# A change to a kernel

A Trainium2 kernel in Tile. Each change is traced through the code before it is run; then its result is given, and at the end why.

## The inputs

From the reference program:

~~~python
D_MODEL = 1024
BATCH = 1
SEQ = 1024
DEPTH = 2
HEAD_DIM = 64
N_HEADS = D_MODEL // HEAD_DIM
INNER = N_HEADS * HEAD_DIM
ROT_DIM = HEAD_DIM // 4
ROPE_THETA = 500000.0
DSWA_GROUPS = ((128, 1), (512, 4), (2048, 16))
N_GROUPS = len(DSWA_GROUPS)
BLOCK = 128
N_MIXERS = 2
EPS = 1e-6
FOX_IN = 4 * INNER + N_HEADS
DSW_IN = 3 * N_GROUPS * INNER + INNER
kernel_name = "fox_dilated_swa_gated_hybrid"
_drawn_inputs = setup_inputs
def setup_inputs(seed: int = 0) -> dict:
    key = jax.random.key(seed)
    ks = jax.random.split(key, 13)
    n_fox = (DEPTH + 1) // N_MIXERS
    n_dsw = DEPTH // N_MIXERS
    f32 = jnp.float32
    x = jax.random.normal(ks[0], (BATCH, SEQ, D_MODEL), f32)
    offset = jax.random.randint(ks[1], (BATCH, 1), 0, 4096, dtype=jnp.int32)
    positions = offset + jnp.arange(SEQ, dtype=jnp.int32)[None, :]
    norm_g = 1.0 + 0.02 * jax.random.normal(ks[2], (DEPTH, D_MODEL), f32)
    fox_w_in = jax.random.normal(ks[3], (n_fox, D_MODEL, FOX_IN), f32) * D_MODEL ** -0.5
    fox_b_f = jax.random.uniform(ks[4], (n_fox, N_HEADS), f32, minval=1.0, maxval=4.0)
    fox_q_norm = 1.0 + 0.02 * jax.random.normal(ks[5], (n_fox, HEAD_DIM), f32)
    fox_k_norm = 1.0 + 0.02 * jax.random.normal(ks[6], (n_fox, HEAD_DIM), f32)
    fox_w_out = jax.random.normal(ks[7], (n_fox, INNER, D_MODEL), f32) * (2 * INNER) ** -0.5
    dsw_w_in = jax.random.normal(ks[8], (n_dsw, D_MODEL, DSW_IN), f32) * D_MODEL ** -0.5
    dsw_q_norm = 1.0 + 0.02 * jax.random.normal(ks[9], (n_dsw, N_GROUPS, HEAD_DIM), f32)
    dsw_k_norm = 1.0 + 0.02 * jax.random.normal(ks[10], (n_dsw, N_GROUPS, HEAD_DIM), f32)
    dsw_w_out = jax.random.normal(ks[11], (n_dsw, INNER, D_MODEL), f32) * (2 * INNER) ** -0.5
    return {"x": x, "positions": positions, "norm_g": norm_g,
            "fox_w_in": fox_w_in, "fox_b_f": fox_b_f, "fox_q_norm": fox_q_norm,
            "fox_k_norm": fox_k_norm, "fox_w_out": fox_w_out,
            "dsw_w_in": dsw_w_in, "dsw_q_norm": dsw_q_norm, "dsw_k_norm": dsw_k_norm,
            "dsw_w_out": dsw_w_out}
def setup_inputs(seed=0):
    import zlib
    import numpy as np
    out = dict(_drawn_inputs(seed))
    spreads = {}
    factors = {'norm_g': 8.0, 'fox_q_norm': 8.0, 'fox_k_norm': 8.0, 'dsw_q_norm': 8.0, 'dsw_k_norm': 8.0}
    for name, (base, spread) in spreads.items():
        noise = np.random.default_rng([zlib.crc32(name.encode()), seed]).standard_normal(out[name].shape)
        drawn = base * np.exp(spread * noise) if base else spread * noise
        out[name] = __import__('jax').numpy.asarray(drawn.astype(out[name].dtype))
    for name, factor in factors.items():
        out[name] = (out[name] * factor).astype(out[name].dtype)
    return out
~~~

## The kernel

This version passes the check below. Parts that the changes do not touch are left out, as marked.

~~~python
import heapq
from contextlib import ExitStack
import numpy as np
import concourse.bass as bass
import concourse.tile as tile
from concourse import mybir
from concourse.masks import make_identity
from concourse._compat import with_exitstack
F32 = mybir.dt.float32
F32R = mybir.dt.float32r
F16 = mybir.dt.float16
BF16 = mybir.dt.bfloat16
I32 = mybir.dt.int32
AF = mybir.ActivationFunctionType
ALU = mybir.AluOpType
AX = mybir.AxisListType
PSUM = bass.MemoryType.PSUM
DRAM = bass.MemoryType.DRAM
P = 128
D = 1024
S = 1024
KT = D // P
NT = S // P
NH = 16
HD = 64
NHP = NH // 2
ROT = HD // 4
NG = 3
EPS = 1e-6
THETA = 500000.0
NEG = -1.0e30
BIG = 3.0e38
CB = 2
PARTS = ((0, 384), (384, 256), (640, 384))
N2 = 2 * CB
def tile_rows(g, t):
    if g == 0:
        return slice(t * P, (t + 1) * P, 1)
    if g == 1:
        z, b = t // 2, t % 2
        return slice(z + 512 * b, z + 512 * b + 4 * 127 + 1, 4)
    return slice(t, t + 8 * 127 + 1, 8)
def tile_cols(g, t):
    if g < 2:
        return slice(t * P, (t + 1) * P, 1)
    a = 2 * P * (t % 4) + t // 4
    return slice(a, a + 2 * 127 + 1, 2)
class Flow:
    def __init__(self):
        self.now = self.seq = 0
        self.heap = []
    def at(self, slot, fn):
        heapq.heappush(self.heap, (slot, self.seq, fn))
        self.seq += 1
    def tick(self):
        self.now += 1
        while self.heap and self.heap[0][0] <= self.now:
            heapq.heappop(self.heap)[2]()
    def drain(self):
        while self.heap:
            self.tick()
@with_exitstack
def trunk(ctx, tc, ins, out, cfg):
# ... lines 64 to 70 left out
    def pool(name, bufs, space=None):
        if space is None:
            return ctx.enter_context(tc.tile_pool(name=name, bufs=bufs))
        return ctx.enter_context(tc.tile_pool(name=name, bufs=bufs, space=space))
    const = pool("const", 1)
    w_p = pool("w", 1)
    sb = pool("sb", 2)
    sm = pool("sm", 4)
# ... lines 79 to 82 left out
    flow = Flow()
    layer = {}
    def next_layer(bufs):
        if layer:
            layer["cm"].__exit__(None, None, None)
        layer["bufs"] = bufs
        layer["cm"] = tc.tile_pool(name="layer", bufs=1)
        layer["pool"] = layer["cm"].__enter__()
    def lay(shape, dtype, name, tag):
        return layer["pool"].tile(shape, dtype, name=name, tag=tag, bufs=layer["bufs"][tag])
    next_layer(cfg["l1"])
    y_d = dram.tile([S, D], F32, name="y_d")
    x1_d = dram.tile([S, D], F32, name="x1_d")
    c_d = dram.tile([NH, S], F32, name="c_d")
    gs_d = dram.tile([S, D], F32, name="gs_d")
    xn_d = dram.tile([S, D], F32, name="xn_d")
    og_d = dram.tile([2, NHP, S, 132], F32, name="og_d")
    ident = const.tile([P, P], F32, name="ident")
    make_identity(nc, ident)
    band = const.tile([P, 2 * P], F32, name="band")
    nc.gpsimd.memset(band, 0.0)
    nc.gpsimd.affine_select(band, band, [[-1, 2 * P]], ALU.is_ge, NEG, base=P, channel_multiplier=1)
    nc.gpsimd.affine_select(band, band, [[1, 2 * P]], ALU.is_ge, NEG, base=0, channel_multiplier=-1)
    tri = band[:, P:]
    ident_b = const.tile([P, P], BF16, name="ident_b")
    nc.vector.tensor_copy(ident_b, ident)
    tri_b = const.tile([P, P], BF16, name="tri_b")
    nc.vector.tensor_copy(tri_b, tri)
    par_i = sb.tile([P, P], I32, name="par_i", tag="n2k", bufs=cfg["nb"])
    nc.gpsimd.iota(par_i, [[1, P]], base=P, channel_multiplier=-1)
    nc.vector.tensor_single_scalar(par_i, par_i, 1, ALU.bitwise_and)
    par = const.tile([P, P], F32, name="par")
    nc.vector.tensor_scalar(par, par_i, NEG, None, ALU.mult)
    nc.gpsimd.affine_select(par, par, [[-1, P]], ALU.is_ge, NEG, base=0, channel_multiplier=1)
    xh = const.tile([P, KT, S], F32R, name="xh")
    xl = const.tile([P, KT, S], F32R, name="xl")
    gr = const.tile([P, 4, 2, HD], F32, name="gr")
    sg = const.tile([P, 4], F32, name="sg")
    isg = const.tile([P, 4], F32, name="isg")
    ek = const.tile([P, 4], F32, name="ek")
    iek = const.tile([P, 4], F32, name="iek")
    def pow2_floor(dst, src):
        nc.vector.tensor_single_scalar(dst.bitcast(I32), src.bitcast(I32), 0x7F800000, ALU.bitwise_and)
    def gain_tables():
        gb = lay([P, 4, 2, HD], F32, name="gb", tag="ga")
        nc.sync.dma_start(gb, gains.partition_broadcast(P))
        nc.vector.scalar_tensor_tensor(gr[:, :, 1], gb[:, :, 0], HD ** -0.5, gb[:, :, 1], ALU.mult, ALU.mult)
        nc.vector.memset(gr[:, :, 0], 1.0)
        nc.vector.tensor_reduce(ek, gb[:, :, 1, :ROT], AX.X, ALU.max, apply_absolute_value=True)
        pow2_floor(ek, ek)
        nc.vector.tensor_scalar(ek, ek, 2.0 ** -60, 2.0 ** 60, ALU.max, ALU.min)
        nc.vector.reciprocal(iek, ek)
        for g in range(1, 4):
            nc.vector.tensor_scalar(gr[:, g, 1, :ROT], gb[:, g, 0, :ROT], ek[:, g : g + 1], HD ** -0.5, ALU.mult, ALU.mult)
            nc.vector.tensor_scalar(gr[:, g, 0, :ROT], gb[:, g, 1, :ROT], iek[:, g : g + 1], None, ALU.mult)
        nc.vector.tensor_reduce(sg, gr[:, :, 1], AX.X, ALU.max, apply_absolute_value=True)
        pow2_floor(sg, sg)
        nc.vector.tensor_scalar(sg, sg, 2.0 ** -8, 2.0 ** 12, ALU.max, ALU.min)
        nc.vector.reciprocal(isg, sg)
        for g in range(4):
            nc.vector.tensor_scalar(gr[:, g, 1], gr[:, g, 1], isg[:, g : g + 1], None, ALU.mult)
            nc.vector.tensor_scalar(gr[:, g, 0], gr[:, g, 0], sg[:, g : g + 1], None, ALU.mult)
    cs = const.tile([P, 24, ROT], F32, name="cs")
    sn = const.tile([P, 24, ROT], F32, name="sn")
    def rotary_tables():
        half = ROT // 2
        pi = sm.tile([P, 24], I32, name="rt_pi", bufs=1)
        nc.sync.dma_start(pi, pos)
        pf = sm.tile([P, 24], F32, name="rt_pf", bufs=1)
# ... lines 152 to 165 left out
        def wrap(t):
            nc.vector.tensor_scalar(rnd, t, mg, None, ALU.add)
            nc.vector.tensor_scalar(rnd, rnd, -mg, None, ALU.add)
            nc.vector.tensor_sub(t, t, rnd)
# ... lines 170 to 184 left out
    def exp_tables():
        tc.keep_in_program_order(nc.scalar.preload_act_table_set("natural_log_exp_and_others"))
    gmax = const.tile([P, 2], F32, name="gmax")
    gmax2 = const.tile([P, 2], F32, name="gmax2")
    ones_f = sb.tile([P, P], F32, name="ones_f", tag="n2k", bufs=cfg["nb"])
    nc.vector.memset(ones_f, 1.0)
    ones = const.tile([P, P], F32R, name="ones")
# ... lines 192 to 194 left out
    class Weights:
        def __init__(self, src, n, vcols=None, layer=0):
            self.src, self.n, self.vcols, self.layer = src, n, vcols, layer
            self.raw, self.slabs, self.vs = {}, [], None
            if vcols is not None:
                self.vm = sm.tile([P, KT // 2], F32, name="vm", tag="vm")
                self.vm2 = sm.tile([P, KT // 2], F32R, name="vm2", tag="vm2")
        def load(self, i):
            self.raw[i] = w_p.tile([P, 2, 384], F32, name="raw", tag="raw", bufs=2)
            nc.sync.dma_start(self.raw[i][:, :, : self.n], self.src[:, 2 * i : 2 * i + 2, :])
        def bound(self, i):
            if self.vcols is None:
                return
            nc.vector.tensor_reduce(self.vm[:, i : i + 1], self.raw[i][:, :, self.vcols], AX.XY, ALU.max, apply_absolute_value=True)
            if i == KT // 2 - 1:
                nc.vector.tensor_mul(self.vm2, self.vm, self.vm)
        def scale(self):
# ... lines 212 to 215 left out
            v1 = sm.tile([P, 1], F32, name="v1", tag="v1")
# ... lines 217 to 223 left out
            self.vs = sm.tile([P, 1], F32, name="vs", tag="vs")
            nc.vector.tensor_scalar(self.vs.bitcast(I32), e, -1.0, float(267 << 23), ALU.mult, ALU.add)
        def split(self, k):
            raw, n = self.raw[k // 2], self.n
            if "w2" in layer["bufs"] and k >= KT - 2:
                w = lay([P, 2, 384], F32R, name="w2", tag="w2")
            else:
                w = w_p.tile([P, 2, 384], F32R, name="w", tag="w", bufs=cfg["wbufs"])
            nc.scalar.copy(w[:, 0, :n], raw[:, k % 2, :n])
            eng = nc.vector if (cfg["wl"][self.layer] >> k) & 1 else nc.gpsimd
            eng.tensor_sub(w[:, 1, :n], raw[:, k % 2, :n], w[:, 0, :n].bitcast(F32))
            self.slabs.append(w)
        def ahead(self):
            s0 = flow.now
            for i in range(KT // 2):
                flow.at(s0 + cfg["wload"][i], lambda i=i: self.load(i))
                flow.at(s0 + cfg["wbound"][i], lambda i=i: self.bound(i))
            flow.at(s0 + cfg["wscale"], self.scale)
            for k in range(KT):
                flow.at(s0 + cfg["wsplit"][k], lambda k=k: self.split(k))
            return self
    def part(src, i, layer=0):
        return Weights(src[i], src[i].shape[2], None, layer)
    def project(w, cols, last=None):
        n = w.n
        ps = under["ps"] = ps_pj.tile([P, 512], F32, name="pj", tag="pj")
        for k in range(KT):
            assert k < KT - 2 or last is None or last in turned
            for i, (a, j) in enumerate(((xh, 0), (xh, 1), (xl, 0))):
                nc.tensor.matmul(ps[:, :n], a[:, k, cols], w.slabs[k][:, j, :n], start=(k == 0 and i == 0), stop=(k == KT - 1 and i == 2))
            if k % 2:
                flow.tick()
        return ps
    def transpose_half(row, h, t, own=False):
        transpose_rows(row, 4 * h, 4, t, own)
    def transpose_rows(row, k0, n, t, own=False):
        pt = ps_o.tile([P, 512], F32, name="pt", tag="o") if own else ps_pj.tile([P, 512], F32, name="pt", tag="pj")
        for j in range(n):
            nc.tensor.transpose(pt[:, j * P : (j + 1) * P], row[:, j * P : (j + 1) * P], ident)
        pv = pt[:, : n * P].rearrange("p (k s) -> p k s", k=n)
        dh = xh[:, k0 : k0 + n, t * P : (t + 1) * P]
        nc.scalar.copy(dh, pv)
        nc.vector.tensor_sub(xl[:, k0 : k0 + n, t * P : (t + 1) * P], pv, dh.bitcast(F32))
    def inv_sqrt(y, v, n, a):
        nc.scalar.activation(y, v, AF.Ln)
        nc.scalar.activation(y, y, AF.Exp, scale=-0.5)
        nc.vector.tensor_mul(a, y, y)
        nc.vector.scalar_tensor_tensor(a, a, -0.5, v, ALU.mult, ALU.mult)
        nc.vector.scalar_tensor_tensor(y, a, 1.5, y, ALU.add, ALU.mult)
    def rows2(name, tag="ga"):
        return [lay([P, 512], F32, name=f"{name}{h}", tag=tag) for h in range(2)]
    def norm_rows(xt, gbc):
        sq = lay([P, 512], F32, name="nsq", tag="ptt")
        ss = sm.tile([P, 2], F32, name="nss", tag="nss")
        for h in range(2):
            nc.scalar.activation(sq, xt[h], AF.Square, accum_out=ss[:, h : h + 1])
        v = sm.tile([P, 3], F32, name="nv", tag="nv")
# ... lines 281 to 287 left out
    def load_gbc(layer):
        gbc = lay([P, D], F32, name="gbc", tag="ph")
        nc.sync.dma_start(gbc, norm_g[layer].partition_broadcast(P))
        gm = gmax[:, layer : layer + 1]
        nc.vector.tensor_reduce(gm, gbc, AX.X, ALU.max, apply_absolute_value=True)
        nc.vector.tensor_mul(gmax2[:, layer : layer + 1], gm, gm)
        nc.vector.tensor_scalar(gmax2[:, layer : layer + 1], gmax2[:, layer : layer + 1], 2.0 * D, None, ALU.mult)
        return gbc
    def heads_begin():
        u = sb.tile([P, 2, 4, HD], F32, name="u", tag="u", bufs=cfg["ub"])
        sq = sb.tile([P, 2, 4 * HD], F32, name="sq", tag="sq", bufs=cfg["qb"])
        return u, sq, {}
    def heads_tile(ps, gi, t, hd, vt, vs):
        u, sq = hd[:2]
        nc.vector.tensor_mul(
            u[:, t % 2].rearrange("p (a b) d -> p a b d", a=2),
            ps[:, : 4 * HD].rearrange("p (a b d) -> p a b d", a=2, b=2),
            gr[:, gi].unsqueeze(2).broadcast_to([P, 2, 2, HD]),
        )
        nc.scalar.activation(sq[:, t % 2], ps[:, : 4 * HD], AF.Square)
        if t % 2:
            with tc.high_priority(cfg["ph_"]):
                heads_sums(ps, gi, t - 1, hd)
        pv = ps[:, 256:384].rearrange("p (e d) -> p e d", e=2)
        nc.scalar.activation(vt[:, t, :, HD : 2 * HD], pv, AF.Copy, scale=vs)
        nc.vector.scalar_tensor_tensor(vt[:, t, :, :HD], pv, vs, vt[:, t, :, HD : 2 * HD], ALU.mult, ALU.subtract)
    def heads_sums(ps, gi, t, hd):
        sq, w = hd[1:]
        w["ss"], w["a"], w["y"] = (ps[:, 384 + 8 * i : 392 + 8 * i].rearrange("p (i b) -> p i b", i=2) for i in range(3))
        nc.vector.tensor_reduce(w["ss"], sq.rearrange("p i (b d) -> p i b d", d=HD), AX.X, ALU.add)
        v = w["v"] = sm.tile([P, 2, 4], F32, name="rs_v", tag="rs_v4")
        if gi > 0:
            nc.vector.tensor_scalar(v, w["ss"], 1.0 / HD, EPS, ALU.mult, ALU.add)
        else:
            nc.vector.scalar_tensor_tensor(v, w["ss"], 1.0 / HD, rx[:, 2, t : t + 2].unsqueeze(2).broadcast_to([P, 2, 4]), ALU.mult, ALU.add)
    def heads_pair(gi, t, hd):
        u, sq, w = hd
        if gi > 0:
            half = ROT // 2
            ti = (gi - 1) * NT + t
            c = cs[:, ti : ti + 2].unsqueeze(2)
            s = sn[:, ti : ti + 2].unsqueeze(2)
            ra = sm.tile([P, 2, 4, ROT], F32, name="ra", tag="ra", bufs=2)
            rb = sm.tile([P, 2, 4, ROT], F32, name="rb", tag="rb", bufs=2)
            nc.gpsimd.tensor_mul(ra, u[:, :, :, :ROT], c.broadcast_to([P, 2, 4, ROT]))
            nc.gpsimd.tensor_mul(rb[:, :, :, :half], u[:, :, :, half:ROT], s[:, :, :, :half].broadcast_to([P, 2, 4, half]))
            nc.gpsimd.tensor_mul(rb[:, :, :, half:], u[:, :, :, :half], s[:, :, :, half:].broadcast_to([P, 2, 4, half]))
            nc.gpsimd.tensor_add(u[:, :, :, :ROT], ra, rb)
        v, a, y = w["v"], w["a"], w["y"]
        r = sm.tile([P, 2, 4], F32, name="rs_y", tag="rs_y4")
        nc.scalar.activation(r, v, AF.Ln)
        nc.scalar.activation(r, r, AF.Exp, scale=-0.5)
        nc.scalar.activation(a, r, AF.Square)
        nc.vector.scalar_tensor_tensor(a, a, -0.5, v, ALU.mult, ALU.mult)
        nc.vector.scalar_tensor_tensor(y, a, 1.5, r, ALU.add, ALU.mult)
        hl = sb.tile([P, 2, 6, 2, HD], F16, name="hl", tag="hl", bufs=cfg["hb"])
        nc.vector.tensor_mul(u, u, y.unsqueeze(3).broadcast_to([P, 2, 4, HD]))
        nc.scalar.copy(hl[:, :, :4, 0], u)
        nc.gpsimd.tensor_sub(hl[:, :, :4, 1], u, hl[:, :, :4, 0])
        nc.vector.tensor_copy(hl[:, :, 4:], hl[:, :, 2:4, ::-1])
        qk_t = lay([P, 12, P], F16, name="qk_t", tag="qk_t")
        nc.sync.dma_start_transpose(qk_t, hl.rearrange("p i a b d -> p (i a b d)"))
        return qk_t.rearrange("p (i a) s -> p i a s", i=2)
    def key_runs(look):
        runs = []
        for j in look:
            if runs and j % 2 and runs[-1][0] == j - 1:
                runs[-1][1] = 2
            else:
                runs.append([j, 1])
        return runs
    def scores(s, qk, i, e, keys, more):
        c0 = 0
        for kk, j, cnt in keys:
            for h, blk in enumerate((2 + e, 4 + e)):
                nc.tensor.matmul(
# ... lines 364 to 366 left out
                    start=(h == 0),
                    stop=(h == 1 and not more),
                    skip_group_check=True,
                )
            c0 += cnt * P
    def v_tile(vs):
        vt = sb.tile([P, NT, 2, 129], F16, name="vt", tag="vt")
        nc.vector.tensor_scalar(vt[:, :, :, 128], vs.unsqueeze(2).broadcast_to([P, NT, 2]), 1.0, None, ALU.mult)
        return vt
    def gates(src, w, nxt, before=None, after=None, rows=None):
        for h, (c0, n) in enumerate(PARTS):
            w2 = part(src, h + 1).ahead() if h < 2 else nxt().ahead()
            for t in range(NT):
                if h == 0 and before is not None:
                    before(t)
                pg = project(w, tile_cols(0, t))
                if w.n > n:
                    after(t, pg[:, n : w.n])
                ps = pg[:, :n]
                e = sb.tile([P, n], F32, name="ge", tag="n2k", bufs=cfg["nb"])
                nc.vector.tensor_scalar(e, ps, -1.0 if rows is None else rows[:, 1, t : t + 1], 44.0, ALU.mult, ALU.min)
                nc.scalar.activation(e, e, AF.Exp)
                nc.scalar.activation(e, e, AF.Ln, bias=1.0)
                nc.scalar.activation(e, e, AF.Exp, scale=-1.0)
                if rows is None:
                    nc.vector.tensor_mul(e, e, ps)
                else:
                    nc.vector.scalar_tensor_tensor(e, e, rows[:, 0, t : t + 1], ps, ALU.mult, ALU.mult)
                nc.sync.dma_start(gs_d[t * P : (t + 1) * P, c0 : c0 + n], e)
            w = w2
        return w
    def p_transpose(ne, nk, exps, splits):
        ph = lay([P, ne, 2, nk], F16, name="ph", tag="ph")
        pt = lay([P, ne * 2 * nk // P, P], F16, name="ptt", tag="ptt")
        for p, acc in exps:
# ... lines 402 to 409 left out
        return pt.rearrange("p (e a k) s -> p e a k s", a=2, e=ne)
    def pv(o, e, blocks, vt):
        n = len(blocks)
        for b, (hi, lo, j) in enumerate(blocks):
            nc.tensor.matmul(o[:, e, :], hi, vt[:, j, e, HD:], start=(b == 0), stop=False, skip_group_check=True)
            nc.tensor.matmul(o[:, e, :HD], hi, vt[:, j, e, :HD], start=False, stop=False, skip_group_check=True)
            nc.tensor.matmul(o[:, e, :], lo, vt[:, j, e, HD:], start=False, stop=(b == n - 1), skip_group_check=True)
    exp_tables()
    gt = const.tile([P, KT], F32, name="gt")
    nc.sync.dma_start(gt, ins["norm_gt"])
    rx = const.tile([P, 3, NT], F32, name="rx")
    xts = {}
    def load_xt(t):
        xts[t] = rows2("xt")
        for h in range(2):
            nc.sync.dma_start(xts[t][h].rearrange("p (k s) -> p k s", k=4), ins["xt"][t, :, 4 * h : 4 * h + 4, :])
    def split_xt(t):
        for h, xt in enumerate(xts.pop(t)):
            xv = xt.rearrange("p (k s) -> p k s", k=4)
            (nc.gpsimd if cfg["xm"] >> h & 1 else nc.vector).tensor_mul(xv, xv, gt[:, 4 * h : 4 * h + 4].unsqueeze(2).broadcast_to([P, 4, P]))
            dh = xh[:, 4 * h : 4 * h + 4, t * P : (t + 1) * P]
            nc.scalar.copy(dh, xv)
            nc.vector.tensor_sub(xl[:, 4 * h : 4 * h + 4, t * P : (t + 1) * P], xv, dh.bitcast(F32))
    def row_factor(t):
# ... lines 434 to 437 left out
        ss = sm.tile([P, 2], F32, name="nss", tag="nss")
        for h in range(2):
            nc.scalar.activation(sq, xr[h], AF.Square, accum_out=ss[:, h : h + 1])
        v = sm.tile([P, 3], F32, name="nv", tag="nv")
# ... lines 442 to 448 left out
    for i in range(KT // 2):
        w.load(i)
        if i < 2:
            (split_xt if i == 0 else load_xt)(i)
        w.split(2 * i)
        w.split(2 * i + 1)
    split_xt(1)
    row_factor(0)
    def x_ready(t):
        if t + 2 < NT:
            load_xt(t + 2)
            split_xt(t + 2)
        if t + 1 < NT:
            row_factor(t + 1)
        if t == 1:
            load_gbc(0)
        if t == 3:
            gain_tables()
    bfb = const.tile([P, NH], F32, name="bfb")
    nc.sync.dma_start(bfb, b_f.partition_broadcast(P))
    zt = const.tile([P, NT, NH], F32, name="zt")
    def forget_logits(t, ps):
        nc.vector.scalar_tensor_tensor(zt[:, t], ps, rx[:, 0, t : t + 1], bfb, ALU.mult, ALU.add)
        if t < NT - 1:
            return
        a = sm.tile([P, NT, NH], F32, name="fa", bufs=1)
        nc.vector.scalar_tensor_tensor(a, zt, -1.0, zt, ALU.mult, ALU.max)
        nc.scalar.activation(a, a, AF.Exp, scale=-1.0)
        nc.scalar.activation(a, a, AF.Ln, bias=1.0)
        nc.vector.tensor_scalar(zt, zt, -1.0, 0.0, ALU.mult, ALU.max)
        nc.vector.tensor_add(zt, zt, a)
        flow.at(flow.now + 6, forget_sums)
    def forget_sums():
        one = sb.tile([NH, 512], F32, name="one", tag="n2k", bufs=cfg["nb"])
        nc.vector.memset(one, 1.0)
        c = lay([NH, S], F32, name="fc", tag="ph")
        for h in range(2):
            pz = ps_s.tile([P, 512], F32, name="pz", tag="s")
            for j in range(4):
                nc.tensor.transpose(pz[:NH, j * P : (j + 1) * P], zt[:, 4 * h + j], ident)
            nc.vector.tensor_tensor_scan(c[:, h * 512 : (h + 1) * 512], one, pz[:NH], c[:, 511:512] if h else 0.0, ALU.mult, ALU.add)
        nc.sync.dma_start(c_d, c)
    def urgent(fn, key, slot):
        def go():
            if cfg[key]:
                with tc.high_priority(cfg[key]):
                    fn()
            else:
                fn()
        flow.at(slot, go)
    bcs = {}
    def load_bc(hp, h):
        for e in range(2):
            bcs[hp, e, h] = lay([P, 512], F32, name="bc", tag="ga")
            nc.sync.dma_start(bcs[hp, e, h], c_d[2 * hp + e, h * 512 : (h + 1) * 512].partition_broadcast(P))
    def fox_tile(hp, t, gs, kts, vt, e0):
        LS, LP = cfg["lsf"], cfg["lpf"]
        nk = (t + 1) * P
        st = {}
        pieces = [(a, min(a + 512, nk)) for a in range(0, nk, 512)]
        both = len(pieces) == 1
        accs = {}
        ptl = {}
        ps = {0: [], 1: []}
        def score(e, c):
            a, b = pieces[c]
            if c == 0:
                accs[e] = BIG
                st["acc"] = sm.tile([P, 2], F32, name="acc", tag="acc", bufs=8)
            if t < 2:
                if e == 0:
                    st["p"] = lay([P, 2, nk], F32, name="p", tag="p")
                p = st["p"][:, e]
            else:
                p = lay([P, b - a], F32, name="p", tag="p")
            ps[e].append(p)
            s = ps_s.tile([P, 512], F32, name="s", tag="s")
            runs = [(kts[j // 2], j % 2, n) for j, n in key_runs(range(a // P, b // P))]
            scores(s, kts[t // 2], t % 2, e, runs, b < nk)
            if b == nk:
                nc.tensor.matmul(s[:, t * P - a : b - a], ident_b, tri_b, start=False, stop=True, skip_group_check=True)
            acc = st["acc"][:, c : c + 1]
            nc.vector.tensor_tensor_reduce(p, s[:, : b - a], bcs[hp, e, a // 512][:, : b - a], -1.0, accs[e], ALU.add, ALU.min, acc)
            accs[e] = acc
            pl = (cfg["pl"] & 1, cfg["pl"] >> 1 & 1)
            if c < len(pieces) - 1 or both and e == 0:
                return
            if both:
                exps = [(ps[i][0], accs[i]) for i in range(2)]
                if t < 2:
                    splits = [(slice(0, 2), slice(0, nk), st["p"], pl[1])]
                else:
                    splits = [(i, slice(0, nk), ps[i][0], pl[i]) for i in range(2)]
                pt = p_transpose(2, nk, exps, splits)
                for i in range(2):
                    ptl[i] = [(pt[:, i, 0, j], pt[:, i, 1, j], j) for j in range(t + 1)]
            else:
                exps = [(p, accs[e]) for p in ps[e]]
                splits = [(0, slice(*pieces[i]), ps[e][i], pl[i]) for i in range(2)]
                pt = p_transpose(1, nk, exps, splits)
                ptl[e] = [(pt[:, 0, 0, j], pt[:, 0, 1, j], j) for j in range(t + 1)]
        def values(e):
            if e == 0:
                st["o"] = ps_o.tile([P, 2, HD + 1], F32, name="o", tag="o")
            pv(st["o"], e, ptl[e], vt)
            if e == 1:
                finish()
        def finish():
            o = st["o"]
            rec = sm.tile([P, 2], F32, name="rec", tag="rec")
            nc.vector.reciprocal(rec, o[:, :, HD])
            y = sb.tile([P, P], F32, name="y", tag="y")
            for e in range(2):
                nc.vector.scalar_tensor_tensor(y[:, e * HD : (e + 1) * HD], o[:, e, :HD], rec[:, e : e + 1], gs[:, e * HD : (e + 1) * HD], ALU.mult, ALU.mult)
            if hp == NHP - 1:
                turn_last(y, t, flow.now + 2)
            else:
                nc.sync.dma_start(y_d[t * P : (t + 1) * P, hp * P : (hp + 1) * P], y)
        ts, tv = cfg["fox"][both]
        for e in range(2):
            for c in range(len(pieces)):
                urgent(lambda e=e, c=c: score(e, c), "ps", e0 + LS + ts[e * len(pieces) + c])
            urgent(lambda e=e: values(e), "pv", e0 + LS + LP + tv[e])
    def turn_y(t, g, slots):
        for h, (n, (s0, s1)) in enumerate(zip((4, 3), slots)):
            def load(h=h, n=n, s1=s1):
                yt = lay([P, 512], F32, name="yt", tag="ga")
                nc.sync.dma_start(yt[:, : n * P], y_d[tile_rows(g, t), 512 * h : 512 * h + n * P])
                flow.at(s1, lambda: transpose_rows(yt, 4 * h, n, t))
            flow.at(s0, load)
    def turn_last(y, t, s):
        def go():
            transpose_rows(y, KT - 1, 1, t)
            turned.add(t)
        flow.at(s, go)
    def fox_weights(hp):
        return Weights(w_fox[hp], 384, slice(256, 384), 0)
    w = gates(w_fgate, w, lambda: fox_weights(0), x_ready, forget_logits, rx)
    for hp in range(NHP):
        w2 = (fox_weights(hp + 1) if hp + 1 < NHP else part(w_fo, 0)).ahead()
        s0 = flow.now
        if hp == 0:
            load_bc(0, 0)
        flow.at(s0 + cfg["lsf"] + 5, lambda hp=hp: load_bc(hp, 1))
        if hp + 1 < NHP:
            flow.at(s0 + 20, lambda hp=hp: load_bc(hp + 1, 0))
        kts = []
        vt = v_tile(w.vs)
        vsr = sm.tile([P, NT], F32, name="vsr", tag="vsr")
        nc.vector.tensor_scalar(vsr, rx[:, 0], w.vs, None, ALU.mult)
        for t in range(NT):
            if t % 2 == 0:
                gsl = sb.tile([P, 2, P], F32, name="gsf", tag="gsl", bufs=cfg["gb"])
                nc.sync.dma_start(gsl, gs_d[t * P : (t + 2) * P, hp * P : (hp + 1) * P].rearrange("(t p) d -> p t d", p=P))
            ps = project(w, tile_cols(0, t))
            if t % 2 == 0:
                hd = heads_begin()
            heads_tile(ps, 0, t, hd, vt, vsr[:, t : t + 1])
            if t % 2:
                with tc.high_priority(cfg["ph_"]):
                    kts.append(heads_pair(0, t - 1, hd))
                for i in range(2):
                    fox_tile(hp, t - 1 + i, gsl[:, i], kts, vt, flow.now - 4 + 4 * i)
            if hp == NHP - 1:
                turn_y(t, 0, [(flow.now + a, flow.now + b) for a, b in cfg["ty"]])
        w = w2
    for h, (c0, n) in enumerate(PARTS):
        w2 = (part(w_fo, h + 1) if h < 2 else part(w_gate, 0)).ahead()
        if h == 1:
            gbc2 = load_gbc(1)
            rotary_tables()
        for t in range(NT):
            rows = slice(t * P, (t + 1) * P)
            xr = sb.tile([P, n], F32, name="xr", tag="n2k", bufs=cfg["nb"])
            nc.sync.dma_start(xr, x[rows, c0 : c0 + n])
            if h == 2:
                xf = rows2("xf")
                nc.sync.dma_start(xf[0], x1_d[rows, :512])
                nc.sync.dma_start(xf[1][:, : c0 - 512], x1_d[rows, 512:c0])
            ps = project(w, tile_cols(0, t), t)
            if h < 2:
                xo = sb.tile([P, n], F32, name="xo", tag="n2k", bufs=cfg["nb"])
                nc.vector.tensor_add(xo, ps[:, :n], xr)
                nc.sync.dma_start(x1_d[rows, c0 : c0 + n], xo)
            else:
                nc.vector.tensor_add(xf[1][:, c0 - 512 :], ps[:, :n], xr)
                nc.sync.dma_start(x1_d[rows, c0:], xf[1][:, c0 - 512 :])
                xn = norm_rows(xf, gbc2)
                for i in range(2):
                    nc.sync.dma_start(xn_d[rows, i * 512 : (i + 1) * 512], xn[i])
                    flow.at(flow.now + cfg["lx"] + i, lambda xn=xn, i=i, t=t: transpose_half(xn[i], i, t))
        w = w2
    turned.clear()
    order = [(hp, 0) for hp in range(NHP)] + [(hp, g) for hp in range(NHP) for g in (2, 1)]
    def dsw_weights(ci):
        hp, g = order[ci]
        return Weights(w_dsw[g, hp], 384, slice(256, 384), 1)
    def switch(t):
        if t == NT - 1:
            next_layer(cfg["l2"])
    w = gates(w_gate, w, lambda: dsw_weights(0), switch)
    written = set()
    def dsw_pair(g, t0, qks, vt, done, get, LSD, LPD):
        mask = par if g == 2 else None
        look, at = [], [0]
        for i in range(2):
            b = ((t0 + i), i, 0)[g]
            look.append([t0 + i - 1, t0 + i] if b > 0 else [t0 + i])
            at.append(at[i] + 2 * len(look[i]) * P)
        n = at[2]
        st = {}
        def score():
            st["p"] = lay([P, n], F32, name="p", tag="p")
            st["dst"] = get()
            ss = [ps_s.tile([P, 512], F32, name="s2", tag="s") for e in range(2)]
            for i in range(2):
                js = range(t0 + i + 1 - len(look[i]), t0 + i + 1)
                keys = [(qks[1 + j // 2 - t0 // 2], j % 2, c) for j, c in key_runs(js)]
                for e in range(2):
                    scores(ss[i][:, 2 * e * P :], qks[1], i, e, keys, False)
            for i in range(2):
                acc = st["dst"][:, i, :, 65]
                nb = len(look[i])
                nk = nb * P
                p = st["p"][:, at[i] : at[i + 1]].rearrange("p (e k) -> p e k", e=2)
                m = mask if mask is not None else (band if nb > 1 else tri)
                for e in range(2):
                    nc.vector.tensor_tensor_reduce(p[:, e], ss[i][:, 2 * e * P : 2 * e * P + nk], m, -1.0, BIG, ALU.add, ALU.min, acc[:, e : e + 1])
                    nc.scalar.activation(p[:, e], p[:, e], AF.Exp, bias=acc[:, e : e + 1], scale=-1.0)
            ph = lay([P, 2, n], F16, name="ph", tag="ph")
            pt = st["pt"] = lay([P, 2, n // P, P], F16, name="ptt", tag="ptt")
            nc.scalar.copy(ph[:, 0], st["p"])
            nc.gpsimd.tensor_sub(ph[:, 1], st["p"], ph[:, 0])
            nc.sync.dma_start_transpose(pt.rearrange("p a k s -> p (a k) s"), ph.rearrange("p a k -> p (a k)"))
        def values():
            pt, dst = st["pt"], st["dst"]
            ob = ps_o.tile([P, 512], F32, name="ob", tag="o")
            o = ob[:, : N2 * (HD + 1)].rearrange("p (i e d) -> p i e d", i=2, e=2)
            for i in range(2):
                nb = len(look[i])
                for e in range(2):
                    k = at[i] // P + e * nb
                    pv(o[:, i], e, [(pt[:, 0, k + x], pt[:, 1, k + x], j) for x, j in enumerate(look[i])], vt)
            done(dst, ob)
        urgent(score, "ps", flow.now + LSD)
        urgent(values, "pv", flow.now + LSD + LPD)
    def weigh(cmb):
        av = cmb[0].rearrange("p g t e d -> p g (t e) d")
        nm = av[:, :, :, 65]
        mm = sm.tile([P, N2], F32, name="mm", tag="mm")
        nc.vector.tensor_reduce(mm, nm.rearrange("p g n -> p n g"), AX.X, ALU.min)
        wt = cmb[2] = sm.tile([P, 3, N2], F32, name="wt", tag="wt")
        nc.gpsimd.tensor_sub(wt, mm.unsqueeze(1).broadcast_to([P, 3, N2]), nm)
        nc.scalar.activation(wt, wt, AF.Exp)
        ag = av[:, 1:, :, : HD + 1]
        nc.gpsimd.tensor_mul(ag, ag, wt[:, 1:].unsqueeze(3).broadcast_to([P, 2, N2, HD + 1]))
        nc.gpsimd.tensor_add(ag[:, 0], ag[:, 0], ag[:, 1])
    def combine(hp, t, cmb, ob):
        gv = cmb[1].rearrange("p t (e d) -> p (t e) d", e=2)
        o = ob[:, : N2 * (HD + 1)].rearrange("p (n d) -> p n d", n=N2)
        nc.vector.tensor_mul(o, o, cmb[2][:, 0].unsqueeze(2).broadcast_to([P, N2, HD + 1]))
        nc.vector.tensor_add(o, o, cmb[0][:, 1, :, :, : HD + 1].rearrange("p t e d -> p (t e) d"))
        den = sm.tile([P, N2], F32, name="den", tag="den")
        nc.vector.reciprocal(den, o[:, :, HD])
        y = o[:, :, :HD]
        nc.vector.tensor_mul(y, y, den.unsqueeze(2).broadcast_to([P, N2, HD]))
        t0 = t - CB + 1
        y2 = sb.tile([P, N2, HD], F32, name="y2", tag="gsl", bufs=cfg["gb"])
        nc.vector.tensor_mul(y2, y, gv)
        if hp == NHP - 1:
            for i in range(CB):
                turn_last(y2.rearrange("p (t e) d -> p t (e d)", e=2)[:, i], t0 + i, flow.now + 3 + i)
        else:
            nc.sync.dma_start(
                pair_rows(y_d[:, hp * P : (hp + 1) * P], t),
                y2.rearrange("p (t e) d -> p t (e d)", e=2),
            )
    def pair_rows(v, t):
        return v.rearrange("(b p z) d -> z p b d", b=CB, p=P)[t // CB]
    def load_cmb(hp, t, cmb):
        assert all((hp, g, i) in written for g, i in [(0, i) for i in range(NT)] + [(2, t // 2), (2, t // 2 + 4)])
        cmb[1] = sb.tile([P, CB, P], F32, name="gsd", tag="gsl", bufs=cfg["gb"])
        for gg in range(2):
            nc.sync.dma_start(
                cmb[0][:, 1 + gg].rearrange("p t e d -> p t (e d)"),
                pair_rows(og_d[gg, hp], t),
            )
        nc.sync.dma_start(cmb[1], pair_rows(gs_d[:, hp * P : (hp + 1) * P], t))
    def reload_x(t):
        xt = rows2("x2")
        for h in range(2):
            nc.sync.dma_start(xt[h], xn_d[tile_rows(1, t), h * 512 : (h + 1) * 512])
            flow.at(flow.now + 5 + h, lambda h=h: transpose_half(xt[h], h, t, True))
    for ci, (hp, g) in enumerate(order):
        w2 = (dsw_weights(ci + 1) if ci + 1 < len(order) else part(w_do, 0)).ahead()
        vt = v_tile(w.vs)
        qks = [None]
        for t in range(NT):
            if ci == NHP - 1:
                reload_x(t)
            ps = project(w, tile_cols(g, t))
            LSD, LPD = cfg["lsd"][max(0, ci - len(order) + 3)]
            if t % 2 == 0:
                hd = heads_begin()
            heads_tile(ps, g + 1, t, hd, vt, w.vs)
            if t % 2 == 0:
                continue
            t0 = t - 1
            with tc.high_priority(cfg["ph_"]):
                qks = [qks[-1], heads_pair(g + 1, t0, hd)]
            if g != 1:
                def done(og, ob, g=g, hp=hp, t0=t0):
                    nc.scalar.copy(og[:, :, :, : HD + 1], ob[:, : N2 * (HD + 1)].rearrange("p (i e d) -> p i e d", i=2, e=2))
                    rows = og_d[g // 2, hp].rearrange("(i p) d -> i p d" if g == 0 else "(p i) d -> i p d", p=P)
                    nc.sync.dma_start(rows[t0 : t0 + 2].rearrange("i p d -> p i d"), og.rearrange("p i e d -> p i (e d)"))
                    written.update(((hp, g, t0), (hp, g, t0 + 1)))
                dsw_pair(g, t0, qks, vt, done, lambda: lay([P, 2, 2, 66], F32, name="og", tag="og"), LSD, LPD)
            else:
                cmb = {}
                def get(cmb=cmb):
                    cmb[0] = lay([P, 3, CB, 2, 66], F32, name="cmb", tag="cmb")
                    return cmb[0][:, 0]
                def done(dst, ob, hp=hp, t=t, cmb=cmb):
                    if hp == NHP - 1:
                        combine(hp, t, cmb, ob)
                    else:
                        flow.at(flow.now + 1, lambda: combine(hp, t, cmb, ob))
                dsw_pair(g, t0, qks, vt, done, get, LSD, LPD)
                flow.at(flow.now + LSD + 2, lambda hp=hp, t0=t0, cmb=cmb: load_cmb(hp, t0, cmb))
                flow.at(flow.now + LSD + LPD - 5, lambda cmb=cmb: weigh(cmb))
                if hp == NHP - 1:
                    for i in range(2):
                        turn_y(t0 + i, 1, [(flow.now + a + 2 * i, flow.now + b + 2 * i) for a, b in cfg["ty2"]])
        w = w2
    for h, (c0, n) in enumerate(PARTS):
        w2 = part(w_do, h + 1).ahead() if h < 2 else None
        for t in range(NT):
            rows = tile_rows(1, t)
            xr = sb.tile([P, n], F32, name="xr", tag="n2k", bufs=cfg["nb"])
            nc.sync.dma_start(xr, x1_d[rows, c0 : c0 + n])
            ps = project(w, tile_cols(0, t), t)
            nc.vector.tensor_add(xr, ps[:, :n], xr)
            nc.sync.dma_start(out[rows, c0 : c0 + n], xr)
        w = w2
    flow.drain()
    layer["cm"].__exit__(None, None, None)
CFG = dict(pin=1, xm=2, wl=(0x50, 0x50), ps=0, pv=100, ph_=100, ph=1, wbufs=12, gb=3, pl=3, um=3, lsf=16, lpf=8, lsd=((16, 16), (14, 11), (12, 10)), ty=((2, 6), (4, 8)), ty2=((0, 4), (1, 5)), lx=6, hb=1, ub=2, qb=1, nb=3, fox=(((0, 0, 2, 2), (2, 4)), ((0, 0), (4, 4))), l1=dict(ga=7, ptt=3, ph=2, p=4, qk_t=6), l2=dict(ga=4, cmb=3, ptt=3, ph=2, p=2, qk_t=4, og=3), wload=(0, 8, 18, 20), wbound=(5, 15, 24, 26), wscale=28, wsplit=(6, 6, 16, 16, 29, 29, 30, 30))
def host_layout(inputs):
    a = {k: np.asarray(v) for k, v in inputs.items()}
    c = np.ascontiguousarray
    wi = a["fox_w_in"][0]
    wd = a["dsw_w_in"][0]
    def parts(w):
        w = w.reshape(KT, P, D).transpose(1, 0, 2)
        return [c(w[:, :, c0 : c0 + n]) for c0, n in PARTS]
    r = {}
    r["x"] = c(a["x"][0])
    ps = a["positions"][0]
    cols = [ps[tile_rows(g, t)] for g in range(3) for t in range(NT)]
    r["xt"] = c(r["x"].reshape(NT, P, KT, P).transpose(0, 3, 2, 1))
    r["norm_gt"] = c(a["norm_g"][0].reshape(KT, P).T)
    r["pos"] = c(np.stack(cols, axis=1))
    r["norm_g"] = c(a["norm_g"])
    gl = [a["fox_q_norm"][0], a["fox_k_norm"][0]]
    for g in range(3):
        gl += [a["dsw_q_norm"][0, g], a["dsw_k_norm"][0, g]]
    r["gains"] = c(np.stack(gl).reshape(4, 2, HD))
    r["b_f"] = c(a["fox_b_f"][0])
    r["w_fox"] = c(wi[:, : 3 * D].reshape(KT, P, 3, NHP, P)[:, :, (1, 0, 2)].transpose(3, 1, 0, 2, 4).reshape(NHP, P, KT, 384))
    for nm, w in (("w_fgate", wi[:, 3 * D : 4 * D]), ("w_fo", a["fox_w_out"][0]), ("w_gate", wd[:, 9 * D :]), ("w_do", a["dsw_w_out"][0])):
        for i, w_i in enumerate(parts(w)):
            r[f"{nm}{i}"] = w_i
    r["w_fgate1"] = c(np.concatenate([r["w_fgate1"], wi[:, 4 * D :].reshape(KT, P, NH).transpose(1, 0, 2)], axis=2))
    r["w_dsw"] = c(wd[:, : 9 * D].reshape(KT, P, 3, 3, NHP, P)[:, :, (1, 0, 2)].transpose(3, 4, 1, 0, 2, 5).reshape(3, NHP, P, KT, 384))
    return r
def kernel(**inputs):
# ... lines 825 to 829 left out
    for name, arr in arrays.items():
        feed[f"in_{name}"] = arr
        ins[name] = nc.dram_tensor(f"in_{name}", arr.shape, mybir.dt.from_np(arr.dtype), kind="ExternalInput").ap()
    out = nc.dram_tensor("out_0", (S, D), F32, kind="ExternalOutput").ap()
# ... lines 834 to 838 left out
~~~

## The check

Each version is built for the chip and then run in the instruction-level simulator with its race detector on. The run must end, and the outputs must be finite and agree with the reference within bounds. A version can fail by a data race, a semaphore race, a deadlock, NaN or inf, wrong values, a read of memory that it has not written, or a refusal by the build. The simulator fills memory that was never written with NaN and refuses most reads of bytes that still belong to an earlier tile. Tile gives a tile its slot at its first write; tiles of one tag take their slots in the order in which the code first writes them, while other ready work may be reordered; a deadlock over slots is found when the kernel is built.

## Change 1, to the kernel above

~~~diff
--- before.py
+++ after.py
@@ -370,7 +370,7 @@
                 )
             c0 += cnt * P
     def v_tile(vs):
-        vt = sb.tile([P, NT, 2, 129], F16, name="vt", tag="vt")
+        vt = lay([P, NT, 2, 129], F16, name="vt", tag="vt")
         nc.vector.tensor_scalar(vt[:, :, :, 128], vs.unsqueeze(2).broadcast_to([P, NT, 2]), 1.0, None, ALU.mult)
         return vt
     def gates(src, w, nxt, before=None, after=None, rows=None):
@@ -466,12 +466,12 @@
             gain_tables()
     bfb = const.tile([P, NH], F32, name="bfb")
     nc.sync.dma_start(bfb, b_f.partition_broadcast(P))
-    zt = const.tile([P, NT, NH], F32, name="zt")
+    zt = lay([P, NT, NH], F32, name="zt", tag="p")
     def forget_logits(t, ps):
         nc.vector.scalar_tensor_tensor(zt[:, t], ps, rx[:, 0, t : t + 1], bfb, ALU.mult, ALU.add)
         if t < NT - 1:
             return
-        a = sm.tile([P, NT, NH], F32, name="fa", bufs=1)
+        a = lay([P, NT, NH], F32, name="fa", tag="p")
         nc.vector.scalar_tensor_tensor(a, zt, -1.0, zt, ALU.mult, ALU.max)
         nc.scalar.activation(a, a, AF.Exp, scale=-1.0)
         nc.scalar.activation(a, a, AF.Ln, bias=1.0)
@@ -497,12 +497,12 @@
                 fn()
         flow.at(slot, go)
     bcs = {}
-    def load_bc(hp, h):
-        for e in range(2):
+    def load_bc(hp, h, es=(0, 1)):
+        for e in es:
             bcs[hp, e, h] = lay([P, 512], F32, name="bc", tag="ga")
             nc.sync.dma_start(bcs[hp, e, h], c_d[2 * hp + e, h * 512 : (h + 1) * 512].partition_broadcast(P))
-    def fox_tile(hp, t, gs, kts, vt, e0):
-        LS, LP = cfg["lsf"], cfg["lpf"]
+    def fox_tile(hp, t, kts, vt, sl):
+        LP = cfg["lpf"]
         nk = (t + 1) * P
         st = {}
         pieces = [(a, min(a + 512, nk)) for a in range(0, nk, 512)]
@@ -512,6 +512,9 @@
         ps = {0: [], 1: []}
         def score(e, c):
             a, b = pieces[c]
+            if e == 0 and c == 0:
+                gs = st["gs"] = lay([P, P], F32, name="gsf", tag="gsl")
+                nc.sync.dma_start(gs, gs_d[t * P : (t + 1) * P, hp * P : (hp + 1) * P])
             if c == 0:
                 accs[e] = BIG
                 st["acc"] = sm.tile([P, 2], F32, name="acc", tag="acc", bufs=8)
@@ -559,7 +562,7 @@
             nc.vector.reciprocal(rec, o[:, :, HD])
             y = sb.tile([P, P], F32, name="y", tag="y")
             for e in range(2):
-                nc.vector.scalar_tensor_tensor(y[:, e * HD : (e + 1) * HD], o[:, e, :HD], rec[:, e : e + 1], gs[:, e * HD : (e + 1) * HD], ALU.mult, ALU.mult)
+                nc.vector.scalar_tensor_tensor(y[:, e * HD : (e + 1) * HD], o[:, e, :HD], rec[:, e : e + 1], st["gs"][:, e * HD : (e + 1) * HD], ALU.mult, ALU.mult)
             if hp == NHP - 1:
                 turn_last(y, t, flow.now + 2)
             else:
@@ -567,14 +570,14 @@
         ts, tv = cfg["fox"][both]
         for e in range(2):
             for c in range(len(pieces)):
-                urgent(lambda e=e, c=c: score(e, c), "ps", e0 + LS + ts[e * len(pieces) + c])
-            urgent(lambda e=e: values(e), "pv", e0 + LS + LP + tv[e])
+                urgent(lambda e=e, c=c: score(e, c), "ps", sl + ts[e * len(pieces) + c])
+            urgent(lambda e=e: values(e), "pv", sl + LP + tv[e])
     def turn_y(t, g, slots):
         for h, (n, (s0, s1)) in enumerate(zip((4, 3), slots)):
             def load(h=h, n=n, s1=s1):
                 yt = lay([P, 512], F32, name="yt", tag="ga")
                 nc.sync.dma_start(yt[:, : n * P], y_d[tile_rows(g, t), 512 * h : 512 * h + n * P])
-                flow.at(s1, lambda: transpose_rows(yt, 4 * h, n, t))
+                flow.at(s1, lambda: transpose_rows(yt, 4 * h, n, t, True))
             flow.at(s0, load)
     def turn_last(y, t, s):
         def go():
@@ -589,17 +592,14 @@
         s0 = flow.now
         if hp == 0:
             load_bc(0, 0)
-        flow.at(s0 + cfg["lsf"] + 5, lambda hp=hp: load_bc(hp, 1))
-        if hp + 1 < NHP:
-            flow.at(s0 + 20, lambda hp=hp: load_bc(hp + 1, 0))
+        for h, e, slot in cfg["bc"]:
+            if hp + 1 - h < NHP:
+                flow.at(s0 + slot, lambda n=hp + 1 - h, h=h, e=e: load_bc(n, h, (e,)))
         kts = []
         vt = v_tile(w.vs)
         vsr = sm.tile([P, NT], F32, name="vsr", tag="vsr")
         nc.vector.tensor_scalar(vsr, rx[:, 0], w.vs, None, ALU.mult)
         for t in range(NT):
-            if t % 2 == 0:
-                gsl = sb.tile([P, 2, P], F32, name="gsf", tag="gsl", bufs=cfg["gb"])
-                nc.sync.dma_start(gsl, gs_d[t * P : (t + 2) * P, hp * P : (hp + 1) * P].rearrange("(t p) d -> p t d", p=P))
             ps = project(w, tile_cols(0, t))
             if t % 2 == 0:
                 hd = heads_begin()
@@ -608,7 +608,8 @@
                 with tc.high_priority(cfg["ph_"]):
                     kts.append(heads_pair(0, t - 1, hd))
                 for i in range(2):
-                    fox_tile(hp, t - 1 + i, gsl[:, i], kts, vt, flow.now - 4 + 4 * i)
+                    tt = t - 1 + i
+                    fox_tile(hp, tt, kts, vt, s0 + (4 * cfg["order"][tt] + cfg["so"] if hp < NHP - 1 else 4 * tt + 20))
             if hp == NHP - 1:
                 turn_y(t, 0, [(flow.now + a, flow.now + b) for a, b in cfg["ty"]])
         w = w2
@@ -713,7 +714,7 @@
         y = o[:, :, :HD]
         nc.vector.tensor_mul(y, y, den.unsqueeze(2).broadcast_to([P, N2, HD]))
         t0 = t - CB + 1
-        y2 = sb.tile([P, N2, HD], F32, name="y2", tag="gsl", bufs=cfg["gb"])
+        y2 = lay([P, N2, HD], F32, name="y2", tag="gsl")
         nc.vector.tensor_mul(y2, y, gv)
         if hp == NHP - 1:
             for i in range(CB):
@@ -727,7 +728,7 @@
         return v.rearrange("(b p z) d -> z p b d", b=CB, p=P)[t // CB]
     def load_cmb(hp, t, cmb):
         assert all((hp, g, i) in written for g, i in [(0, i) for i in range(NT)] + [(2, t // 2), (2, t // 2 + 4)])
-        cmb[1] = sb.tile([P, CB, P], F32, name="gsd", tag="gsl", bufs=cfg["gb"])
+        cmb[1] = lay([P, CB, P], F32, name="gsd", tag="gsl")
         for gg in range(2):
             nc.sync.dma_start(
                 cmb[0][:, 1 + gg].rearrange("p t e d -> p t (e d)"),
@@ -792,7 +793,7 @@
         w = w2
     flow.drain()
     layer["cm"].__exit__(None, None, None)
-CFG = dict(pin=1, xm=2, wl=(0x50, 0x50), ps=0, pv=100, ph_=100, ph=1, wbufs=12, gb=3, pl=3, um=3, lsf=16, lpf=8, lsd=((16, 16), (14, 11), (12, 10)), ty=((2, 6), (4, 8)), ty2=((0, 4), (1, 5)), lx=6, hb=1, ub=2, qb=1, nb=3, fox=(((0, 0, 2, 2), (2, 4)), ((0, 0), (4, 4))), l1=dict(ga=7, ptt=3, ph=2, p=4, qk_t=6), l2=dict(ga=4, cmb=3, ptt=3, ph=2, p=2, qk_t=4, og=3), wload=(0, 8, 18, 20), wbound=(5, 15, 24, 26), wscale=28, wsplit=(6, 6, 16, 16, 29, 29, 30, 30))
+CFG = dict(pin=1, bc=((1, 0, 23), (1, 1, 26), (0, 0, 36), (0, 1, 44)), xm=2, wl=(0x50, 0x50), ps=0, pv=100, ph_=100, ph=1, wbufs=12, pl=3, um=3, lpf=8, lsd=((16, 16), (14, 11), (12, 10)), ty=((2, 6), (4, 8)), ty2=((0, 4), (1, 5)), lx=6, hb=1, ub=2, qb=1, nb=3, fox=(((0, 0, 2, 2), (2, 4)), ((0, 0), (4, 4))), order=(2, 3, 5, 7, 4, 6, 8, 9), so=18, l1=dict(ga=6, ptt=3, ph=2, p=4, qk_t=6, vt=3, gsl=4), l2=dict(ga=4, cmb=3, ptt=3, ph=2, p=2, qk_t=3, og=3, vt=3, gsl=3), wload=(0, 8, 18, 20), wbound=(5, 15, 24, 26), wscale=28, wsplit=(6, 6, 16, 16, 29, 29, 30, 30))
 def host_layout(inputs):
     a = {k: np.asarray(v) for k, v in inputs.items()}
     c = np.ascontiguousarray
~~~

### Trace

1. The hunks.
- `v_tile`: `vt` moves from `sb` (2 slots) to the layer pool, tag `vt`, 3 slots.
- `zt` and `fa` move to the layer pool, tag `p` (4 slots in l1).
- `load_bc` takes a head list; tag `ga`.
- `fox_tile` takes an absolute slot `sl`; `score(0, 0)` loads its own gate tile, layer tag `gsl`; `finish` reads `st["gs"]`.
- `turn_y` transposes with `own=True`: PSUM tag `o` instead of `pj`.
- The head loop loads `bc` at `cfg["bc"]` slots and places tiles by `cfg["order"]`.
- `y2`, `gsd` move to layer tag `gsl`.
- CFG: l1 ga 7→6, vt=3, gsl=4; l2 qk_t 4→3, vt=3, gsl=3.

2. The clock. `project` ticks four times, so one `hp` spans 32 ticks. `fox_tile` is called for tiles (0,1) at s0+8, (2,3) at +16, (4,5) at +24, (6,7) at +32. With `4*order+18` the offsets `sl` for t=0..7 are 26, 30, 38, 46, 34, 42, 50, 54. All lie after the call, so `kts[j // 2]` exists. For hp=7, `4*tt+20` gives 20..48. The old value for tt=0 was 8−4+16=20, so the last pair keeps its timing.

3. Is each `bcs` key set before it is read? `n = hp+1-h`. Key (hp,e,1) loads at s0+23 (e=0) and +26 (e=1). The first readers are t=4, c=1: `score(0,1)` at +34, `score(1,1)` at +36 (`ts=(0,0,2,2)`); for hp=7 at +36, +38. Key (hp+1,0,0) loads at s0+36, which is s0'+4, and (hp+1,1,0) at s0'+12; the first reader is at s0'+26, or +20 for hp=7. hp=0 has `load_bc(0, 0)`. Every key precedes its reader.

4. Do 6 `ga` slots suffice? Last reads, in the hp frame: t=7 at +54 (e=0) and +56 (e=1), for both halves. In the next frame these are +22 and +24. Live tiles in frame hp+1: four old tiles until +22; (0,0) at +4 makes 5; (1,0) at +12 makes 6; at +22 two are freed; +23 makes 5; +24 frees two; +26 makes 4. The peak equals 6, each release traced before the write needing it.
For hp=7 the `yt` tiles join. `ty=((2,6),(4,8))`: after tile t (now = 4t+4), loads fall at 4t+6 and 4t+8, transposes at 4t+10 and 4t+12. At +4 five are live. At +6 `yt` makes 6. At +8 the second `yt` makes 7 and waits for a slot. The first `yt` is transposed at +10, on TensorE. That transposition needs its own load, a PSUM `o` slot, and the projection's reads of `xh` for tile 0, all earlier. So a release is possible here; the next step follows further.

5. hp=7 continued, `ga` write order: bc(7,0,0)@4, yt00@6, yt01@8, yt10@10, bc(7,1,0)@12, yt11@12, yt20@14, yt21@16, yt30@18. The four hp=6 tiles are held until t=7 of hp=6 scores at +22, +24; bc(7,0,0) is held to +48. One slot remains. yt00 takes it, frees it, then yt01, then yt10. Then bc(7,1,0) takes it (pushed at the loop start, before yt11's load) and holds it to +50. yt11 then needs a slot of an hp=6 tile, freed by the scores at +22. Traced in program order, `transpose_rows` of yt11 at +16 stands on TensorE before those scores. If Tile may reorder ready work here, the question is whether hp=6's t=7 scores depend on yt11 through a tag.

6. Tag order around that wait. With `own=True`, yt11's `pt` is tag `o`, traced at +16. The hp=6 t=7 scores use tags `s`, `p`, `acc`, `gsl`, `ph`, `ptt`. Earlier users of these must drain through `values`, which writes tag `o`. hp=6 offsets in frame 7: t=2 at +6, t=5 at +10, t=3 at +14, t=6 at +18, t=7 at +22. `values` opens `o` at sl+8+tv[0]: t=2 at +18 (tv=4), t=5 at +20 (tv=2), t=3 at +26, t=6 at +28, t=7 at +32. The `o` tile of t=2 at +18 is written after the `pt` of yt11 at +16, since one tag is first written in code order. So every `values` from t=2 onward is blocked until yt11 is loaded.

7. Can the t=7 score run with those `values` blocked? Tag `ptt` has 3 slots, released by `pv`. Writes in frame 7: t=4 at +2 and +4, freed by `values` at +12, +14 (its `o` precedes +16, fine). Then t=2 at +6 (one tile), t=5 at +10 and +12 (two): three slots, all held by blocked `values`. t=3's `pt` at +14 gets none. The lines of `p_transpose` that fill `ph` and `pt` are left out; the printed lines show `ph` with 2 slots feeding `pt`. t=3 holds one `ph`. t=6, e=0 (+18) takes the second, freeing its `p` tiles. t=6, e=1 (+20) writes two `p` tiles and gets no `ph`. Also at +20, hp=7 t=0 writes one `p`: three of four. At +22 `score(0,0)` of t=7 could take the fourth `p`, and its reduce is the last read of bc(6,0,0), which would free a slot.

8. That escape needs testing against `gsl`. The gate tile loads at `score(0,0)` and is freed in `finish`: t=2, 5, 3, 6 hold the four slots, so later gate loads wait. The scores do not read `gs`, so this blocks only if the queue order does; the scheduler places a waiting DMA later. The `s` tiles are freed by the reduces. `acc` has 8 slots: those of t=2, t=5 and t=3 are freed after exp; enough. hp=7 t=0 at +20 needs `qk_t` pair 0 (6 slots: four old, two new) and bc(7,1,0), both present. `project` of tile 1 precedes the `xh` overwrite. So t=7 `score(0,0)` has its `p`, `s`, `acc`, `kts`. Count of `p` at +20: hp=6 t=6's tasks were pushed at frame 6 +32, so two tiles; hp=7 t=0 one tile `[P,2,nk]`; t=3's two tiles were freed into `ph`. The fourth slot is free, the reduce runs, bc(6,0,0) is released, yt11 loads. The cycle of steps 5–7 opens by exactly one slot.

9. After the escape. yt11 is transposed, `o` of t=2 follows yt20's `pt` (traced +18, pushed at +14; `values` pushed earlier, so first). One rotating `ga` slot serves yt20, yt21, yt30 (+18), yt31 (+20), yt40 (+22), while `values` drain `ptt`, and the rest of t=7 frees three more. bc(7,·,1) at +23, +26 fit.

10. Are the `y_d` reads stale? `turn_y(t)` reads columns 512..895, which include hp=6's block 768..895. yt for h=1, tile 0, is traced at frame 7 +8. hp=6 t=0 has sl=26; `values(1)` at 26+8+4=38, frame 7 +6: written before. Tile 1: read +12, written 30+12−32=10. Tile 2: read +16; sl=38, `finish` at 38+12−32=+18. The read `nc.sync.dma_start(yt..., y_d[...])` is traced two ticks before the write. Tile 3: read +20, written +26. These rows, columns 768..895 of `y_d`, have no earlier writer. Tile orders read before write, so there is no race. The load fetches unwritten DRAM, which the simulator fills with NaN or refuses. Tile 4: read 24, written 14; tile 6: read 32, written 30; tile 7: 36 against 34.

11. The rest. `vt`: hp's last `values` at +66, frame hp+2 +2, so three are live; 3 slots. `zt`, `fa` are freed by `forget_sums` before scores. l2 `qk_t`=3 and `gsl`=3 are tight. Space: added `vt` 4128 B, less 2 KiB `ga` in l1 and 3 KiB `qk_t` in l2; the total cannot be formed.

12. Weighing. A slot deadlock at build is possible, but step 8 found an exit. The read of unwritten `y_d` for tiles 2 and 3 is certain on every schedule. The first event is the DMA read of never-written memory. The forecast is the unwritten read, with NaN and deadlock as alternatives.

Verdict before the run: it reads memory that it has not written, or goes out of bounds (chance of passing: 4 in 100).

### Result

The version deadlocked.

~~~text
DeadlockException: Deadlock detected!
Tile w_8285 (needed by I-8286, InstTensorCopy from kernel.py::232) is waiting for a slot of tag 'w' (without tag= or offset=, a tile's tag is its name) of pool 'w' (bufs=12); all of that tag's slots are held by w_6583, w_6586, w_6815, w_6818, w_7223, w_7226, w_7262, w_7265, w_7519, w_7522, w_7780, w_7783.
Tile raw_8454 (needed by I-8455, InstDMACopy from kernel.py::204) is waiting for a slot of tag 'raw' (without tag= or offset=, a tile's tag is its name) of pool 'w' (bufs=2); all of that tag's slots are held by raw_7879, raw_7946.
Tile yt_7688 (needed by I-7689, InstDMACopy from kernel.py::579) is waiting for a slot of tag 'ga' of pool 'layer' (bufs=6); all of that tag's slots are held by bc_6496, bc_6692, bc_7042, bc_7142, bc_7433, bc_7641.
Tile gsf_7948 (needed by I-7949, InstDMACopy from kernel.py::517) is waiting for a slot of tag 'gsl' of pool 'layer' (bufs=4); all of that tag's slots are held by gsf_7490, gsf_7595, gsf_7709, gsf_7852.
Tile ptt_7730 (needed by I-7737, InstDmaTransposeAnt from kernel.py::409) is waiting for a slot of tag 'ptt' (without tag= or offset=, a tile's tag is its name) of pool 'layer' (bufs=3); all of that tag's slots are held by ptt_7511, ptt_7612, ptt_7674.
If the tiles on a line above must be live at the same time, raise bufs= for their tag or give some of them another tag.
  line 835, in kernel: with tile.TileContext(nc, schedule_with_timeline_sim=True) as tc:
~~~

## Trying a fix

Steps 5 to 7 found it: yt_7688, tile 1's second load, faces six held bc; its pt precedes values in tag o, so ptt_7730 waits. Step 8's exit never opened. Cure: keep two ga slots for yt by loading bc later. Step 10's unwritten y_d reads need hp 6 in tile order.

~~~diff
--- before.py
+++ after.py
@@ -610,5 +610,5 @@
                 for i in range(2):
                     tt = t - 1 + i
-                    fox_tile(hp, tt, kts, vt, s0 + (4 * cfg["order"][tt] + cfg["so"] if hp < NHP - 1 else 4 * tt + 20))
+                    fox_tile(hp, tt, kts, vt, s0 + (4 * cfg["order"][tt] + cfg["so"] if hp < NHP - 2 else 4 * tt + 20))
             if hp == NHP - 1:
                 turn_y(t, 0, [(flow.now + a, flow.now + b) for a, b in cfg["ty"]])
@@ -794,5 +794,5 @@
     flow.drain()
     layer["cm"].__exit__(None, None, None)
-CFG = dict(pin=1, bc=((1, 0, 23), (1, 1, 26), (0, 0, 36), (0, 1, 44)), xm=2, wl=(0x50, 0x50), ps=0, pv=100, ph_=100, ph=1, wbufs=12, pl=3, um=3, lpf=8, lsd=((16, 16), (14, 11), (12, 10)), ty=((2, 6), (4, 8)), ty2=((0, 4), (1, 5)), lx=6, hb=1, ub=2, qb=1, nb=3, fox=(((0, 0, 2, 2), (2, 4)), ((0, 0), (4, 4))), order=(2, 3, 5, 7, 4, 6, 8, 9), so=18, l1=dict(ga=6, ptt=3, ph=2, p=4, qk_t=6, vt=3, gsl=4), l2=dict(ga=4, cmb=3, ptt=3, ph=2, p=2, qk_t=3, og=3, vt=3, gsl=3), wload=(0, 8, 18, 20), wbound=(5, 15, 24, 26), wscale=28, wsplit=(6, 6, 16, 16, 29, 29, 30, 30))
+CFG = dict(pin=1, bc=((1, 0, 23), (1, 1, 26), (0, 0, 49), (0, 1, 51)), xm=2, wl=(0x50, 0x50), ps=0, pv=100, ph_=100, ph=1, wbufs=12, pl=3, um=3, lpf=8, lsd=((16, 16), (14, 11), (12, 10)), ty=((2, 6), (4, 8)), ty2=((0, 4), (1, 5)), lx=6, hb=1, ub=2, qb=1, nb=3, fox=(((0, 0, 2, 2), (2, 4)), ((0, 0), (4, 4))), order=(2, 3, 5, 7, 4, 6, 8, 9), so=18, l1=dict(ga=6, ptt=3, ph=2, p=4, qk_t=6, vt=3, gsl=4), l2=dict(ga=4, cmb=3, ptt=3, ph=2, p=2, qk_t=3, og=3, vt=3, gsl=3), wload=(0, 8, 18, 20), wbound=(5, 15, 24, 26), wscale=28, wsplit=(6, 6, 16, 16, 29, 29, 30, 30))
 def host_layout(inputs):
     a = {k: np.asarray(v) for k, v in inputs.items()}
~~~

In hp 7's frame four bc and two yt fill ga until the hp 6 scores at +16 and +18 free two bc each; the new ones load at +17 and +19, before their readers at +20. Hp 6 writes y_d rows of tile t at 4t, ahead of the read at 4t+8. Slot counts and space stay. The risk is the shift from permuted hp 5 to ordered hp 6, where gsl and ptt still wait for later releases. Chance of passing: 76 in 100.

The patched version passed the check.

The run confirms that the build ends and that no read of unwritten `y_d` remains; the patched version was not run on a chip. The patch cures the fault and gives up the permuted order for hp 6 and the earlier first-half `bc` loads. "need hp 6 in tile order" is too strong: a later `yt` load would also follow the write. Neither edit was tested alone.

## Why change 1 failed

The deciding rule comes from the message: a tile whose tag has no free slot waits for a release. It also comes from TensorE's order, fixed by `tc.manual_schedule` in the lines left out (`pin=1`), in which the later scores and `values` stand behind the stalled transposition. Before the change, six `bc` tiles were live at that point too, but `ga=7` left one slot for `yt`.

The second fault has its own rule. Where a read of DRAM is traced before the write that should feed it, the order is kept and, if the bytes have no earlier writer, the read meets unwritten bytes.

On a chip. The build stops while the instructions are being ordered, so no program exists and nothing reaches a chip.

The trace in hindsight. Steps 5 to 8 found three of the waits that the message lists, those of `yt`, `ptt` and `gsf`; no step found those of `w` and `raw`. Step 8 expected the three that were found to clear: "The fourth slot is free, the reduce runs, bc(6,0,0) is released, yt11 loads." It assumed without checking that the scores traced from +18 to +22 would run past the stall. On TensorE the code's order is fixed, by `tc.manual_schedule` in the lines left out (`pin=1`), so the exit was not possible.

The printed code showed the danger: the blocked `yt` has its reader traced at +16, before any `bc` release at +22. The patched version brings the first release to +16 and keeps two slots for `yt`.

Step 12 ranked an unwritten read above a build deadlock, which is met first. Step 9 rests on step 8's escape and contradicts itself: `values` of t=2 precedes yt20's `pt`. The counts of step 10 hold, though the deadlock hid that fault and no run showed it.

To carry over. When a change lowers a tag's `bufs` or lengthens its tiles' lives, count the live tiles at every trip, above all where other tiles join the tag, as at the last trip here. If a tile's reader is traced before the release it needs, the build may deadlock: check whether that release waits for the reader, and do not rely on reordering alone.
